# Re-planned opening of the gate projections: first-stage weight order, tile homes, and prefetch and split timing under manual scheduling

A Trainium2 kernel in Tile, reviewed for correctness before it was run.

## The reference

~~~python
import math
import jax, jax.numpy as jnp
from jax import lax
import numpy as np
D_MODEL = 1024
BATCH = 1
SEQ = 1024
DEPTH = 1
D_RNN = D_MODEL
RNN_HEADS = 8
RNN_BLOCK = D_RNN // RNN_HEADS
RNN_CONV = 4
RG_C = 8.0
ATT_HEADS = 8
HEAD_DIM = 128
ATT_WIDTH = ATT_HEADS * HEAD_DIM
Q_BLOCK = 128
D_FF = 3 * D_MODEL
FFN_CONV = 3
EPS = 1e-6
IN_SPLITS = (D_RNN, D_RNN, ATT_WIDTH, ATT_WIDTH, ATT_WIDTH, D_MODEL, D_MODEL)
D_IN = sum(IN_SPLITS)
kernel_name = "hybrid_rglru_stickbreak_adaln_convffn"
def rmsnorm(x, g):
    x32 = x.astype(jnp.float32)
    y = x32 * lax.rsqrt(jnp.mean(x32 * x32, axis=-1, keepdims=True) + EPS)
    return (y * g.astype(jnp.float32)).astype(x.dtype)
def causal_dwconv(x, w, b):
    k_w = w.shape[0]
    s = x.shape[1]
    xp = jnp.pad(x, ((0, 0), (k_w - 1, 0), (0, 0)))
    out = b + w[0] * xp[:, 0:s]
    for k in range(1, k_w):
        out = out + w[k] * xp[:, k:k + s]
    return out
def rg_lru(x, wa, ba, wx, bx, lam):
    b_, s_, c_ = x.shape
    xh = x.reshape(b_, s_, RNN_HEADS, RNN_BLOCK)
    r = jax.nn.sigmoid(jnp.einsum('bshi,hij->bshj', xh, wa).reshape(b_, s_, c_) + ba)
    i = jax.nn.sigmoid(jnp.einsum('bshi,hij->bshj', xh, wx).reshape(b_, s_, c_) + bx)
    log_a = -RG_C * r.astype(jnp.float32) * jax.nn.softplus(-lam.astype(jnp.float32))
    a = jnp.exp(log_a)
    mult = jnp.sqrt(-jnp.expm1(2.0 * log_a))
    u = mult * (i * x).astype(jnp.float32)
    def step(h, inp):
        a_t, u_t = inp
        h = a_t * h + u_t
        return h, h
    h0 = jnp.zeros((b_, c_), jnp.float32)
    _, hs = lax.scan(step, h0, (jnp.swapaxes(a, 0, 1), jnp.swapaxes(u, 0, 1)))
    return jnp.swapaxes(hs, 0, 1).astype(x.dtype)
def head_rmsnorm(x, g):
    return rmsnorm(x, g)
def stick_breaking_attention(q, k, v):
    b_, s_, h_, d_ = q.shape
    nb = s_ // Q_BLOCK
    scale = 1.0 / math.sqrt(d_)
    kh = jnp.transpose(k, (0, 2, 1, 3))
    vh = jnp.transpose(v, (0, 2, 1, 3))
    qb = jnp.transpose(q.reshape(b_, nb, Q_BLOCK, h_, d_), (1, 0, 3, 2, 4))
    key_pos = jnp.arange(s_)
    def one_block(args):
        q_blk, blk = args
        q_pos = blk * Q_BLOCK + jnp.arange(Q_BLOCK)
        mask = key_pos[None, :] < q_pos[:, None]
        z = jnp.einsum('bhqd,bhkd->bhqk', q_blk, kh).astype(jnp.float32) * scale
        log_beta = jax.nn.log_sigmoid(z)
        log_1mb = jnp.where(mask, log_beta - z, 0.0)
        suffix = lax.cumsum(log_1mb, axis=3, reverse=True) - log_1mb
        attn = jnp.where(mask, jnp.exp(log_beta + suffix), 0.0)
        return jnp.einsum('bhqk,bhkd->bhqd', attn.astype(v.dtype), vh)
    out = lax.map(one_block, (qb, jnp.arange(nb)))
    return jnp.transpose(out, (1, 0, 3, 2, 4)).reshape(b_, s_, h_ * d_)
def setup_inputs(seed: int = 0) -> dict:
    key = jax.random.key(seed)
    ks = jax.random.split(key, 24)
    n = jax.random.normal
    L, D = DEPTH, D_MODEL
    u = jax.random.uniform(ks[10], (L, D_RNN), minval=0.9, maxval=0.999)
    a0 = u ** (1.0 / RG_C)
    lam = jnp.log(a0) - jnp.log1p(-a0)
    return {
        "x": n(ks[0], (BATCH, SEQ, D), jnp.float32),
        "c": n(ks[1], (BATCH, D), jnp.float32),
        "ada_w": n(ks[2], (L, D, 6 * D), jnp.float32) * (0.5 * D ** -0.5),
        "ada_b": n(ks[3], (L, 6 * D), jnp.float32) * 0.01,
        "norm1_g": 1.0 + 0.05 * n(ks[4], (L, D), jnp.float32),
        "w_in": n(ks[5], (L, D, D_IN), jnp.float32) * D ** -0.5,
        "conv_w": n(ks[6], (L, RNN_CONV, D_RNN), jnp.float32) * RNN_CONV ** -0.5,
        "conv_b": n(ks[7], (L, D_RNN), jnp.float32) * 0.01,
        "rg_wa": n(ks[8], (L, RNN_HEADS, RNN_BLOCK, RNN_BLOCK), jnp.float32) * RNN_BLOCK ** -0.5,
        "rg_ba": n(ks[9], (L, D_RNN), jnp.float32) * 0.01,
        "rg_wx": n(ks[11], (L, RNN_HEADS, RNN_BLOCK, RNN_BLOCK), jnp.float32) * RNN_BLOCK ** -0.5,
        "rg_bx": n(ks[12], (L, D_RNN), jnp.float32) * 0.01,
        "rg_lambda": lam.astype(jnp.float32),
        "q_norm_g": 1.0 + 0.05 * n(ks[13], (L, HEAD_DIM), jnp.float32),
        "k_norm_g": 1.0 + 0.05 * n(ks[14], (L, HEAD_DIM), jnp.float32),
        "w_out": n(ks[15], (L, D, D), jnp.float32) * D ** -0.5,
        "norm2_g": 1.0 + 0.05 * n(ks[16], (L, D), jnp.float32),
        "ffn_up": n(ks[17], (L, D, 2 * D_FF), jnp.float32) * D ** -0.5,
        "ffn_conv_w": n(ks[18], (L, FFN_CONV, 2 * D_FF), jnp.float32) * FFN_CONV ** -0.5,
        "ffn_conv_b": n(ks[19], (L, 2 * D_FF), jnp.float32) * 0.01,
        "ffn_down": n(ks[20], (L, D_FF, D), jnp.float32) * D_FF ** -0.5,
    }
def reference(x, c, ada_w, ada_b, norm1_g, w_in, conv_w, conv_b, rg_wa, rg_ba, rg_wx, rg_bx,
              rg_lambda, q_norm_g, k_norm_g, w_out, norm2_g, ffn_up, ffn_conv_w, ffn_conv_b,
              ffn_down):
    b_, s_, d_ = x.shape
    cuts = np.cumsum(IN_SPLITS)[:-1].tolist()
    for l in range(DEPTH):
        mod = c @ ada_w[l] + ada_b[l]
        sh1, sc1, gt1, sh2, sc2, gt2 = [m[:, None, :] for m in jnp.split(mod, 6, axis=-1)]
        h = rmsnorm(x, norm1_g[l]) * (1.0 + sc1) + sh1
        p = h @ w_in[l]
        xr, yr, q, k, v, ga, gb = jnp.split(p, cuts, axis=-1)
        xr = causal_dwconv(xr, conv_w[l], conv_b[l])
        y_a = rg_lru(xr, rg_wa[l], rg_ba[l], rg_wx[l], rg_bx[l], rg_lambda[l]) * jax.nn.gelu(yr)
        q = head_rmsnorm(q.reshape(b_, s_, ATT_HEADS, HEAD_DIM), q_norm_g[l])
        k = head_rmsnorm(k.reshape(b_, s_, ATT_HEADS, HEAD_DIM), k_norm_g[l])
        v = v.reshape(b_, s_, ATT_HEADS, HEAD_DIM)
        y_b = stick_breaking_attention(q, k, v)
        mix = jax.nn.sigmoid(ga) * y_a + jax.nn.sigmoid(gb) * y_b
        x = x + gt1 * (mix @ w_out[l])
        h2 = rmsnorm(x, norm2_g[l]) * (1.0 + sc2) + sh2
        up = causal_dwconv(h2 @ ffn_up[l], ffn_conv_w[l], ffn_conv_b[l])
        g_ff, v_ff = jnp.split(up, 2, axis=-1)
        x = x + gt2 * ((jax.nn.gelu(g_ff) * v_ff) @ ffn_down[l])
    return x
_drawn_inputs = setup_inputs
def setup_inputs(seed=0):
    import zlib
    import numpy as np
    out = dict(_drawn_inputs(seed))
    spreads = {}
    factors = {'ada_b': 2.856,
     'conv_b': 5.451,
     'rg_ba': 64.0,
     'rg_bx': 25.317,
     'q_norm_g': 8.0,
     'k_norm_g': 8.0,
     'ffn_conv_b': 8.0}
    for name, (base, spread) in spreads.items():
        noise = np.random.default_rng([zlib.crc32(name.encode()), seed]).standard_normal(out[name].shape)
        drawn = base * np.exp(spread * noise) if base else spread * noise
        out[name] = __import__('jax').numpy.asarray(drawn.astype(out[name].dtype))
    for name, factor in factors.items():
        out[name] = (out[name] * factor).astype(out[name].dtype)
    return out
~~~

## The kernel before

This version passed the check below.

Parts that the change does not touch are left out, as marked.

~~~python
import math
from contextlib import ExitStack
import concourse.bass as bass
import concourse.tile as tile
from concourse import mybir
from concourse._compat import with_exitstack
from concourse.masks import make_identity
F32 = mybir.dt.float32
F32R = mybir.dt.float32r
I32 = mybir.dt.int32
BF16 = mybir.dt.bfloat16
AF = mybir.ActivationFunctionType
ALU = mybir.AluOpType
P = 128
S = 1024
D = 1024
NB = D // P
H2 = 512
HEADS = 8
DFF = 3072
NF = DFF // P
GRP = 6
EPS = 1e-6
RG_C = 8.0
COLS = [("g1", 8), ("cb", 8), ("ba", 8), ("bx", 8), ("lam", 8), ("g2", 8), ("gq", 1), ("gk", 1), ("cw", 32),
        ("ab", 48), ("fb", 48), ("fw", 144)]
RAWS = {"R": 3, "Q": 2, "a": 1, "d": 2}
AHEAD = 2000
@with_exitstack
def trunk(ctx, tc, x, x_t, c, cols, ada_t, w_in, rg_w, w_out, ffn_up, ffn_down, out):
# ... lines 31 to 37 left out
    cst = ctx.enter_context(tc.tile_pool(name="cst", bufs=1))
    A = ctx.enter_context(tc.tile_pool(name="A", bufs=32))
    B = ctx.enter_context(tc.tile_pool(name="B", bufs=8))
    W = ctx.enter_context(tc.tile_pool(name="W", bufs=2))
    def atile(name):
        return A.tile([P, H2], F32R, tag="a", name=name)
    def btile(name):
        return B.tile([P, S], F32, tag="b", name=name)
    def lo_of(out_, full, hi_):
        return tt(out=out_, in0=full, in1=hi_.bitcast(F32), op=ALU.subtract)
    ident = cst.tile([P, P], F32, name="ident")
    make_identity(nc, ident)
    sel = W.tile([P, 4, P], F32, tag="raw", name="sel").rearrange("p k m -> p (k m)")[:, :256].rearrange("p (a b) -> p a b", a=16)
# ... lines 51 to 53 left out
    selr = cst.tile([P, 16, 16], F32R, name="selr")
    nc.vector.tensor_copy(selr, sel)
    par = cst.tile([P, sum(k for _, k in COLS)], F32, name="par")
    nc.sync.dma_start(par, cols)
    mod = cst.tile([P, 48], F32, name="mod")
# ... lines 59 to 65 left out
    pp = one.enter_context(tc.tile_pool(name="m1p", bufs=1, space=bass.MemoryType.PSUM))
    cb = one.enter_context(tc.tile_pool(name="cb", bufs=1)).tile([P, D], F32, name="cb")
    gqs = cst.tile([P, 1], F32, name="gqs")
    def rsqrt(pool, src, p, n, scale, name):
        size = P if p < P else n
        m, r, t = (pool.tile([P, size], F32, tag=f"rs_{k}", name=f"{name}{k}", bufs=1)[:p, :n] for k in "mrt")
        y = pool.tile([P, size], I32, tag="rs_y", name=name + "y", bufs=1)[:p, :n]
# ... lines 73 to 82 left out
    s1 = cst.tile([P, NB], F32, name="s1")
    s2 = cst.tile([P, NB], F32, name="s2")
    sp8 = cst.tile([P, NB], F32, name="sp8")
    nsp8 = cst.tile([P, NB], F32, name="nsp8")
    def wsplit(w, j, n, name, ahead=AHEAD, lo_eng=None):
        kk = 4 // n
        parts = []
        with tc.high_priority(offset=ahead):
            for i in range(NB // kk):
                raw = W.tile([P, kk, n * P], F32, tag="raw", name=f"{name}r{i}", bufs=2)
                for b in range(n):
                    nc.sync.dma_start(raw[:, :, b * P:(b + 1) * P], w[j + b, :, kk * i:kk * i + kk, :])
                wh = W.tile([P, kk, n * P], F32R, tag="wh", name=f"{name}h{i}", bufs=4)
                wl = W.tile([P, kk, n * P], F32R, tag="wl", name=f"{name}l{i}", bufs=4)
# ... lines 97 to 105 left out
    def halves(t, hf):
        return t[:, hf * H2:(hf + 1) * H2]
    def gemm(acc, parts, hi, lo, hfs, ks=range(NB)):
        for k in ks:
            wh, wl = parts[k // 4]
# ... lines 111 to 113 left out
    def in_turn(F, tag, name, dt, n_w, n_f, count={}):
        n = count[tag] = count.get(tag, -1) + 1
        if n % (n_w + n_f) < n_w:
            return W.tile([P, H2], dt, tag=tag, name=name, bufs=n_w)
        return F.tile([P, H2], dt, tag=tag, name=name, bufs=n_f)
# ... lines 119 to 123 left out
    class Seven:
# ... lines 125 to 130 left out
        def part_tiles(self, f, n):
            if n == 5:
                return [self.F.tile([P, H2], F32R, tag=f"x1{a}", name=f"u{a}{f}_5", bufs=2) for a in "hl"]
            return [in_turn(self.F, f"w{a}", f"u{a}{f}_{n}", F32R, 4, 1, self.count) for a in "hl"]
        def parts_of(self, f, n, key, tiles=None):
            h_, l_ = tiles or self.part_tiles(f, n)
            split(self.raw[f, key], h_, l_)
            self.ups[f, n] = h_, l_
        def raw_tile(self, key, name):
            if key == "W":
                return W.tile([P, H2], F32, tag="raw", name=name, bufs=2)
            return self.F.tile([P, H2], F32, tag=f"raw{key}", name=name, bufs=RAWS[key])
# ... lines 143 to 145 left out
        def load(self, f, key, row, half):
            self.raw[f, key] = self.raw_tile(key, f"{key}{f}")
            nc.sync.dma_start(blk(self.raw[f, key]), self.piece(f, row, half))
        def add(self, f, key, row, half):
            nc.gpsimd.dma_start(blk(self.raw[f, key]), self.piece(f, row, half), accum_op=ALU.add)
        def x1(self, f):
            self.parts_of(f, 5, "R")
            self.add(f, "R", 0, 0)
        def x2(self, f):
            self.parts_of(f, 6, "R")
            self.add(f, "R", 0, 1)
        def x3(self, f):
            self.parts_of(f, 7, "Q")
        def x4(self, f):
# ... lines 160 to 163 left out
        def a12(self, f):
            self.parts_of(f, 2, "a")
        def a22(self, f):
            self.parts_of(f, 4, "d")
        def load_r(self, f):
            self.load(f, "R", 1, 0)
            self.add(f, "R", 1, 1)
        def load_q(self, f):
            self.load(f, "Q", 0, 0)
            if f < self.n_early:
                self.add(f, "Q", 1, 0)
        def load_a(self, f):
            if f >= self.n_early:
                self.load(f, "a", 0, 1)
        def load_d(self, f):
            self.load(f, "d", 1, 1)
        def load_yg(self, f):
            if f < self.n_early:
                self.begun_early[f] = btile(f"yg{f}")
                nc.sync.dma_start(self.begun_early[f], self.kept[f])
        def product(self, bank, f, n, first, last, ks=range(4)):
            w = self.ups[f, n] if ks[-1] < 3 else self.ups.pop((f, n))
            for k in ks:
                cols_ = slice(k * P, (k + 1) * P)
                for i, (a, b) in enumerate(((0, 0), (0, 1), (1, 0))):
                    mm(bank, w[a][:, cols_], self.Bm[n][b][k], start=(first and k == 0 and i == 0),
                       stop=(last and k == 3 and i == 2), skip_group_check=True)
        def plus_parts(self, dst, src, n, i, op):
            for part in self.Bm[n]:
                tt(out=dst, in0=src, in1=part[i].bitcast(F32), op=op)
                src = dst
        def keep(self, n, i, full, tile_):
            self.Bm[n][0][i], self.Bm[n][1][i] = tile_(f"b{n}h{i}"), tile_(f"b{n}l{i}")
            split(full, self.Bm[n][0][i], self.Bm[n][1][i])
        def begin(self, f):
            if f >= self.nf:
                return
            bx = self.bank(f"bx{f}")
            if f < self.n_early:
                yg = self.begun_early.pop(f)
                self.product(bx, f, 6, True, False)
                if f in self.stay:
                    yv = btile(f"yv{f}")
                else:
                    yv = self.F.tile([P, S], F32, tag="es", name=f"yv{f}", bufs=self.es_bufs)
                tt(out=halves(yv, 0), in0=bx, in1=halves(yg, 1), op=ALU.add)
            else:
                yg, yv = btile(f"yg{f}"), None
                self.product(bx, f, 1, True, False)
                nc.scalar.copy(halves(yg, 1), bx)
            self.begun[f] = bx, yg, yv
        def up(self, f, extra={}):
            early_n = self.n_early
            is_early = f < early_n
            bx, yg, yv = self.begun.pop(f)
            if yv is None:
                yv = btile(f"yv{f}")
            self.ys[f] = yg, yv
            p1, u, v = halves(yg, 1), halves(yv, 0), halves(yv, 1)
            by = self.bank(f"by{f}")
            steps = dict(enumerate(self.steps(f - 1) if f else [[]] * 5, 1))
            x1, x2, x3, x4, a11, a12, a22 = self.x1, self.x2, self.x3, self.x4, self.a11, self.a12, self.a22
            if not is_early:
                order = (7, 6, 2, 5, 0, 3, 4)
                todo = {1: [(a12, f)], 2: [(self.load_q, f + 2)], 3: [(a11, f + 1)], 4: [(x4, f), (x1, f + 1)],
                        5: [(a22, f), (self.load_r, f + 3), (self.load_a, f + 1)], 6: [(x3, f + 1), (self.load_d, f + 1)],
                        7: [(x2, f + 1)]}
            else:
                order = (7, 5, 0, 3, 4)
                if f + 1 < early_n:
                    todo = {1: [(x2, f + 1)], 2: [(x4, f)], 3: [(a22, f)] + [(x1, f + 2)] * (f + 2 < early_n), 4: [],
                            5: [(x3, f + 1)]}
                elif f + 1 < self.nf:
                    todo = {1: [(a11, f + 1)], 2: [(x4, f), (x1, f + 1)], 3: [(a22, f)], 4: [(x3, f + 1)], 5: [(x2, f + 1)]}
                else:
                    todo = {1: [], 2: [(x4, f)], 3: [(a22, f)], 4: []}
                todo[2] = todo[2] + [(self.load_yg, f + 2), (self.load_q, f + 2)]
                todo[3] = todo[3] + [(self.load_r, f + 3), (self.load_a, f + 1)]
                todo[4] = todo[4] + [(self.load_d, f + 1)]
            def total(dst, bank):
                if is_early:
                    tt(out=dst, in0=bank, in1=p1, op=ALU.add)
                else:
                    nc.scalar.copy(dst, bank)
            for slot, n in enumerate(order, 1):
                if n == 7:
# ... lines 250 to 268 left out
                elif n == 2:
                    tt(out=halves(yg, 0), in0=bz, in1=p1, op=ALU.add)
                elif n == 5:
                    total(v, bx)
                    tt(out=v, in0=by, in1=v, op=ALU.subtract)
                elif n == 3:
                    total(p1, bx)
                elif n == 4:
                    tt(out=u, in0=by, in1=u, op=ALU.subtract)
                for do in steps.get(slot, ()):
                    do()
                for do in extra.get(slot, ()):
                    do()
    ab1 = cst.tile([P, NB], F32, name="ab1")
    nc.vector.tensor_scalar_add(ab1, col("ab", 8, 8), 1.0)
    ada_rows = ada_t.rearrange("(n p) k -> n p k", p=P)
    def load_modulation(j):
        sc, sh = (F1.tile([P, D], F32, tag="es", name=f"ada{n}", bufs=4) for n in (8 + j, j))
        nc.sync.dma_start(sc, ada_rows[8 + j])
        nc.sync.dma_start(sh, ada_rows[j])
        return sc, sh
    def scale_shift(j, sc, sh):
        dot(sc, 8 + j)
        dot(sh, j)
        stt(out=s1[:, j:j + 1], in0=mod[:, 8 + j:9 + j], scalar=ab1[:, j:j + 1], in1=col("g1", j),
            op0=ALU.add, op1=ALU.mult)
        tt(out=mod[:, j:j + 1], in0=mod[:, j:j + 1], in1=col("ab", j), op=ALU.add)
    dram = ctx.enter_context(tc.tile_pool(name="dr", bufs=1, space=bass.MemoryType.DRAM))
    ybd = dram.tile([HEADS, P, S], F32, name="ybd")
    gbd = dram.tile([HEADS, P, S], F32, name="gbd")
    gad = dram.tile([HEADS, P, S], F32, name="gad")
    gts = dram.tile([2, D], F32, name="gts")
    rkd = dram.tile([HEADS, S], F32, name="rkd")
    x2d = dram.tile([NB, P, D], F32, name="x2d")
    b12d = dram.tile([4, P, H2], F32, name="b12d")
    yed = dram.tile([NF, P, S], F32, name="yed")
    td = dram.tile([NF, P, S], F32, name="td")
    ss = cst.tile([P, NB], F32, name="ss")
    begin_ = ExitStack()
    H1 = begin_.enter_context(tc.tile_pool(name="H1", bufs=24))
    F1 = begin_.enter_context(tc.tile_pool(name="F1", bufs=1))
    def h1tile(name, dt=F32R):
        return H1.tile([P, H2], dt, tag="h", name=name)
    def etile(name, dt=F32):
        return F1.tile([P, H2], dt, tag="e", name=name, bufs=3)
    def first_bank(name, count=[-1]):
        count[0] += 1
        return pp.tile([P, H2], F32, tag=("acc", "z", "tp")[count[0] % 3], name=name, bufs=2)
    def transposed(name, hf, j, count=[-1]):
        count[0] += 1
        px = pp.tile([P, H2], F32, tag=("st", "py")[count[0] % 2], name=name, bufs=1)
        for u in range(4):
            nc.tensor.transpose(px[:, u * P:(u + 1) * P], xr[4 * hf + u][:, j * P:(j + 1) * P], ident)
        return px
    def gate_steps(f):
        def finish(row):
# ... lines 325 to 329 left out
            act(y, y, AF.Sigmoid)
            nc.sync.dma_start((gbd if comp == 6 else gad)[h], y)
        return [[lambda: finish(0)], [lambda: finish(1)], [], [], []]
    PAIRS = ([((6, h), (6, h + 1)) for h in range(0, HEADS, 2)] + [((5, h), (5, h + 1)) for h in range(4, HEADS, 2)]
             + [((3, h), (2, h)) for h in range(2)])
    NP = len(PAIRS)
    first_kq = {}
    def pair_piece(f, row, half):
        comp, h = PAIRS[f][row]
        return w_in[comp * NB + h, :, 4 * half:4 * half + 4, :]
    gates = Seven(NP, NP, pair_piece, yed, first_bank, None, gate_steps)
    gates.stay = (NP - 2, NP - 1)
    gates.F, gates.es_bufs = F1, 4
    first_w = []
    turns1 = ([(f, 1) for f in range(5)] + [(f, 2) for f in range(5)]
              + [(5, 1), (6, 1), (5, 2), (7, 1), (6, 2), (7, 2)])
    raw_of = "WWRRRQQddWWdWdWd"
    with tc.manual_schedule():
        xr = [btile(f"xr{t}") for t in range(NB)]
        for k in range(4):
            for part, a in ((0, "h"), (1, "l")):
                gates.Bm[7][part][k] = atile(f"b7{a}{k}")
        ada, hn, hn1, loaded = {}, {}, {}, [0]
        def weights(n):
            for _ in range(n):
                gates.early_load(*turns1[loaded[0]], raw_of[loaded[0]])
                loaded[0] += 1
        def parts(q):
            f, n = turns1[q]
            gates.parts_of(f, n, n, (h1tile(f"uh{f}_1"), h1tile(f"ul{f}_1")) if n == 1 and f < 6 else None)
        def load_x(t):
            nc.sync.dma_start(xr[t], x[t * P:(t + 1) * P, :])
        def load_mod(j):
            if j < NB:
                ada[j] = load_modulation(j)
        def squares(t):
            junk = F1.tile([P, D], BF16, tag="x1h", name=f"junk1_{t}", bufs=2)
            act(junk, xr[t], AF.Square, accum_out=ss[:, t:t + 1])
        def norm(hf):
            ts = range(4 * hf, 4 * hf + 4)
            r = rsqrt(F1, ss[:, 4 * hf:4 * hf + 4], P, 4, 1.0 / D, f"r1_{hf}")
            for i, t in enumerate(ts):
                if i % 2:
                    act(xr[t], xr[t], AF.Identity, scale=r[:, i:i + 1])
                else:
                    tsc(out=xr[t], in0=xr[t], scalar1=r[:, i:i + 1], scalar2=None, op0=ALU.mult)
        def modulated(px, j, *dsts):
            for dst in dsts:
                act(dst, px, AF.Identity, bias=mod[:, j:j + 1], scale=s1[:, j:j + 1])
        def channels(j):
            px = transposed(f"px{j}_0", 0, j)
            n, i = (1, j) if j < 4 else (2, j - 4)
            for part, a in ((0, "h"), (1, "l")):
                gates.Bm[n][part][i] = atile(f"b{n}{a}{i}")
            hn[j] = etile(f"hn{j}")
            modulated(px, j, gates.Bm[n][0][i], hn[j])
            lo_of(gates.Bm[n][1][i], hn.pop(j), gates.Bm[n][0][i])
        def early(f, n, ks=range(4)):
            if n == 1 and ks[0] == 0:
                gates.banks_of[f] = first_bank(f"e{f}")
            bank = gates.banks_of[f]
            gates.product(bank, f, n, n == 1, n == 2, ks)
            if ks[-1] == 3:
                es = etile(f"es{f}_{n}")
                nc.scalar.copy(es, bank)
                nc.sync.dma_start(halves(yed[f], 2 - n), es)
        def second_half(i):
            modulated(transposed(f"px{i}_1", 1, i), i, b12[i])
            nc.sync.dma_start(b12d[i], b12[i])
            modulated(transposed(f"px{4 + i}_1", 1, 4 + i), 4 + i, b22[i])
            t3[i] = etile(f"t3_{i}")
            tt(out=t3[i], in0=b12[i], in1=b22[i], op=ALU.subtract)
            gates.plus_parts(t2s[i], t3[i], 1, i, ALU.subtract)
            stt(out=b12[i], in0=t2s[i], scalar=-1.0, in1=b22[i], op0=ALU.mult, op1=ALU.subtract)
            split(t3[i], gates.Bm[7][0][i], gates.Bm[7][1][i])
        def t4(i):
            t4s[i] = t2s[i] if i < 3 else etile("t4_3")
            gates.plus_parts(t4s[i], t2s[i], 2, i, ALU.add)
        def keep(n, i):
            src, tile_ = {6: (t2s, h1tile), 5: (b12, h1tile), 3: (b22, atile), 4: (t4s, h1tile)}[n]
            gates.keep(n, i, src[i], tile_)
        after = [[(0, 1, (0,)), (1, 1, (0,))],
                 [(0, 1, (1,)), (1, 1, (1,)), (2, 1, (0, 1)), (3, 1, (0, 1))],
                 [(0, 1, (2,)), (1, 1, (2,)), (2, 1, (2,)), (3, 1, (2,)), (4, 1, (0, 1, 2))],
                 [(f, 1, (3,)) for f in range(5)],
                 [(0, 2, (0,)), (1, 2, (0,)), (2, 2, (0,))],
                 [(0, 2, (1,)), (1, 2, (1,)), (2, 2, (1,)), (3, 2, (0, 1)), (4, 2, (0, 1))],
                 [(f, 2, (2,)) for f in range(5)], [(f, 2, (3,)) for f in range(5)]]
        splits = [(2, 3), (4,), (5, 6), (7,), (8, 9), (10,), (), (11, 12)]
        fetch = {0: [lambda: load_mod(2), lambda: weights(3)], 1: [lambda: load_mod(3), lambda: weights(2)],
                 2: [lambda: load_mod(4), lambda: weights(1)], 3: [lambda: load_mod(5), lambda: load_x(4), lambda: weights(2)],
                 4: [lambda: load_mod(6), lambda: load_x(5), lambda: load_x(6)],
                 5: [lambda: load_mod(7), lambda: load_x(7), lambda: gates.load_r(0)],
                 6: [lambda: weights(1), lambda: gates.load_q(0)], 7: [lambda: weights(2), lambda: gates.load_r(1)]}
        nc.sync.dma_start(cb, c.broadcast_to((P, D)))
        load_mod(0)
        for t in range(4):
            load_x(t)
        weights(2)
        load_mod(1)
        weights(2)
        scale_shift(0, *ada.pop(0))
        for t in range(4):
            squares(t)
        norm(0)
        parts(0)
        channels(0)
        parts(1)
        scale_shift(1, *ada.pop(1))
        channels(1)
        for j in range(NB):
            for do in fetch[j]:
                do()
            for q in splits[j]:
                parts(q)
            for f, n, ks in after[j]:
                early(f, n, ks)
            if j + 2 < NB:
                scale_shift(j + 2, *ada.pop(j + 2))
                channels(j + 2)
            if j == 5:
                for t in range(4, NB):
                    squares(t)
            if j == 6:
                norm(1)
        b22, b12, t2s = ([h1tile(f"n{n}_{i}", F32) for i in range(4)] for n in (22, 12, 2))
        t3, t4s = [None] * 4, [None] * 4
        plan = {0: [lambda: weights(1), lambda: gates.x1(0), lambda: gates.load_d(0)], 1: [lambda: gates.load_q(1), lambda: gates.load_yg(0)],
                2: [lambda: gates.x3(0)], 3: [lambda: gates.load_r(2)],
                4: [lambda: gates.x2(0)] + [lambda i=i: keep(6, i) for i in range(4)] + [lambda: gates.x1(1)],
                5: [lambda: gates.load_yg(1), lambda: keep(5, 0), lambda: keep(5, 1)]}
        for s_ in range(6):
            early(*turns1[10 + s_])
            if s_ < 4:
                second_half(s_)
            if 13 + s_ < len(turns1):
                parts(13 + s_)
            for do in plan[s_]:
                do()
        gates.begin(0)
        for i in range(4):
            keep(3, i)
        gates.up(0, {1: [lambda: keep(5, 2), lambda: keep(5, 3), lambda: t4(0)],
                     2: [lambda: t4(1), lambda: t4(2), lambda: keep(4, 0)], 3: [lambda: t4(3), lambda: keep(4, 1), lambda: keep(4, 2), lambda: keep(4, 3)]})
        for f in range(1, NP - 1):
            gates.up(f)
        b12r, v_raw = [None] * 4, []
        def load_b12(i):
            b12r[i] = gates.raw_tile("RRQQ"[i], f"b12r{i}")
            nc.sync.dma_start(b12r[i], b12d[i])
        def keep_b12(i):
            gates.Bm[7][0][i], gates.Bm[7][1][i] = atile(f"b12h{i}"), atile(f"b12l{i}")
            split(b12r[i], gates.Bm[7][0][i], gates.Bm[7][1][i])
        def first_load(i):
            v_raw.append(W.tile([P, 2, 2 * P], F32, tag="raw", name=f"wv0r{i}", bufs=2))
            for b in range(2):
                nc.sync.dma_start(v_raw[-1][:, :, b * P:(b + 1) * P], w_in[4 * NB + b, :, 2 * i:2 * i + 2, :])
        def first_part(i):
            first_w.append(tuple(W.tile([P, 2, 2 * P], F32R, tag=f"w{a}", name=f"wv0{a}{i}", bufs=4) for a in "hl"))
            split(v_raw[i], *first_w[i])
        gates.up(NP - 1, {1: [lambda: first_load(0), lambda: load_b12(0), lambda: load_b12(1), lambda: first_load(1)],
                          2: [lambda: load_b12(2), lambda: load_b12(3), lambda: keep_b12(0), lambda: first_part(0), lambda: first_load(2)],
                          4: [lambda: first_part(1), lambda: first_load(3), lambda: keep_b12(1), lambda: keep_b12(2)],
                          5: [lambda: keep_b12(3), lambda: first_part(2), lambda: first_part(3)]})
        for do in sum(gate_steps(NP - 1), []):
            do()
    hi = [[gates.Bm[1][0][k], gates.Bm[7][0][k]] for k in range(4)] + [[gates.Bm[2][0][k], gates.Bm[3][0][k]] for k in range(4)]
    lo = [[gates.Bm[1][1][k], gates.Bm[7][1][k]] for k in range(4)] + [[gates.Bm[2][1][k], gates.Bm[3][1][k]] for k in range(4)]
    begin_.close()
    m1 = one.enter_context(tc.tile_pool(name="m1", bufs=1, reuse_waits="tile"))
    lam = col("lam", 0, 8)
    tu = cst.tile([P, NB], F32, name="tu")
    ts_ = cst.tile([P, NB], F32, name="ts_")
    tz = cst.tile([P, NB], F32, name="tz")
# ... lines 504 to 506 left out
    nc.vector.reciprocal(ts_, ts_)
    tt(out=ts_, in0=ts_, in1=tu, op=ALU.mult)
    tt(out=tz, in0=ts_, in1=ts_, op=ALU.mult)
    nc.vector.memset(tu, 1.0 / 17)
    for m in (15, 13, 11, 9, 7, 5, 3, 1):
        tt(out=tu, in0=tu, in1=tz, op=ALU.mult)
        nc.vector.tensor_scalar_add(tu, tu, 1.0 / m)
    tt(out=tu, in0=tu, in1=ts_, op=ALU.mult)
    tsc(out=tz, in0=lam, scalar1=-1.0, scalar2=0.0, op0=ALU.mult, op1=ALU.max)
    stt(out=sp8, in0=tu, scalar=2.0, in1=tz, op0=ALU.mult, op1=ALU.add)
    nc.vector.tensor_scalar_mul(sp8, sp8, RG_C)
    nc.vector.tensor_scalar_mul(nsp8, sp8, -1.0)
    nc.vector.tensor_scalar_mul(gqs, col("gq"), 1.0 / math.sqrt(P))
    mix = []
    def proj(comp, h, evac):
        if (comp, h) in first_kq:
# ... lines 523 to 525 left out
            return
        parts = wsplit(w_in, comp * NB + h, 1, f"w{comp}_{h}")
        for hf in range(2):
            acc = pp.tile([P, H2], F32, tag="acc", name=f"acc{comp}_{h}_{hf}", bufs=2)
            gemm({hf: acc}, parts, hi, lo, (hf,))
            with tc.high_priority(offset=AHEAD):
                evac(hf, acc)
    def pre(name):
        return m1.tile([P, H2], F32, tag="pre", name=name, bufs=4)
    def prr(name):
        return m1.tile([P, H2], F32R, tag="prr", name=name, bufs=4)
    def squares(st, base, hf, acc, nm):
        sh, sq, sl_ = prr(f"sh{nm}"), pre(f"sq{nm}"), prr(f"sl{nm}")
        act(sh, acc, AF.Square)
        act(sq, acc, AF.Square)
        lo_of(sl_, sq, sh)
        for s_ in (sh, sl_):
            for t in range(4):
                row = base + 4 * hf + t
                mm(st, selr[:, row], s_[:, t * P:(t + 1) * P], start=(row == 0 and s_ is sh),
                   stop=(row == 15 and s_ is sl_))
    def qk(h):
        st = pp.tile([P, H2], F32, tag="st", name=f"st{h}", bufs=1)[:16, :P]
        kg = [None, None]
        def evac_k(hf, acc):
            kg[hf] = pre(f"kg{h}_{hf}")
            act(kg[hf], acc, AF.Identity, scale=col("gk"))
            squares(st, 0, hf, acc, f"k{h}_{hf}")
        qh = B.tile([P, S], F32R, tag="b", name=f"qh{h}")
        ql = B.tile([P, S], F32R, tag="b", name=f"ql{h}")
        def evac_q(hf, acc):
            act(halves(qh, hf), acc, AF.Identity, scale=gqs)
            stt(out=halves(ql, hf), in0=acc, scalar=gqs, in1=halves(qh, hf).bitcast(F32),
                op0=ALU.mult, op1=ALU.subtract)
            squares(st, 8, hf, acc, f"q{h}_{hf}")
        proj(3, h, evac_k)
        proj(2, h, evac_q)
        with tc.high_priority(offset=AHEAD):
            r16 = rsqrt(m1, st, 16, P, 1.0 / P, f"r{h}")
            ptr = pp.tile([P, H2], F32, tag="st", name=f"rt{h}", bufs=1)[:, :16]
            nc.tensor.transpose(ptr, r16, ident[:16, :16])
            rkq = m1.tile([P, 24], F32, tag="rkq", name=f"rkq{h}", bufs=2)
# ... lines 568 to 570 left out
            kh = B.tile([P, S], F32R, tag="b", name=f"kh{h}")
            kl = B.tile([P, S], F32R, tag="b", name=f"kl{h}")
            for hf in range(2):
                rb = m1.tile([P, H2], F32, tag="prr", name=f"rb{h}_{hf}", bufs=4)
                nc.sync.dma_start(rb, halves(rkd[h:h + 1], hf).broadcast_to((P, H2)))
                tt(out=kg[hf], in0=rb, in1=kg[hf], op=ALU.mult)
                nc.scalar.copy(halves(kh, hf), kg[hf])
                lo_of(halves(kl, hf), kg[hf], halves(kh, hf))
        return qh, ql, kh, kl, rkq
    def values(h):
        parts = wsplit(w_in, 4 * NB + h, 2, f"wv{h}") if h else first_w
        vh = m1.tile([P, NB, 2 * P], F32R, tag="vh", name=f"vh{h}")
        vl = m1.tile([P, NB, 2 * P], F32R, tag="vl", name=f"vl{h}")
        for tq in range(4):
            hf = tq // 2
            acc = pp.tile([P, H2], F32, tag="acc", name=f"accv{h}_{tq}", bufs=2)
            for k in range(NB):
                wh, wl = parts[k // 2]
                for t in range(2):
                    ts_ = slice((tq % 2 * 2 + t) * P, (tq % 2 * 2 + t + 1) * P)
                    for i, (r, w) in enumerate(((hi, wh), (hi, wl), (lo, wh))):
                        mm(acc[:, t * 2 * P:(t + 1) * 2 * P], r[k][hf][:, ts_], w[:, k % 2],
                           start=(k == 0 and i == 0 and t == 0),
                           stop=(k == NB - 1 and i == 2 and t == 1), skip_group_check=True)
            with tc.high_priority(offset=AHEAD):
                sl = slice(2 * tq, 2 * tq + 2)
                src = acc.rearrange("p (t d) -> p t d", t=2)
                nc.scalar.copy(vh[:, sl], src)
                lo_of(vl[:, sl], src, vh[:, sl])
        return vh, vl
    def attention(h, y, qh, ql, kh, kl, rkq, vt):
        vh, vl = vt
        d0 = (h % 2) * P
        for g in range(NB // 2):
            nslab = (2 * g + 5) // 4
            ah = [m1.tile([P, 4, 2, P], F32R, tag="ah", name=f"ah{h}_{g}_{i}", bufs=2) for i in range(nslab)]
            al = [m1.tile([P, 4, 2, P], F32R, tag="al", name=f"al{h}_{g}_{i}", bufs=2) for i in range(nslab)]
            for e in range(2):
                qb = 2 * g + e
                wd = (qb + 1) * P
                qs = slice(qb * P, (qb + 1) * P)
                right = None
                for i in range((qb + 4) // 4 - 1, -1, -1):
                    k0 = i * H2
                    n = min(H2, wd - k0)
                    last = right is None
                    z = pp.tile([P, H2], F32, tag="z", name=f"z{h}_{qb}_{i}", bufs=2)
                    mm(z[:, :n], qh[:, qs], kh[:, k0:k0 + n], start=True, stop=False)
                    mm(z[:, :n], qh[:, qs], kl[:, k0:k0 + n], start=False, stop=False)
                    mm(z[:, :n], ql[:, qs], kh[:, k0:k0 + n], start=False, stop=True)
                    beta = m1.tile([P, H2], F32, tag="beta", name=f"beta{h}_{qb}_{i}", bufs=3)
                    st = m1.tile([P, H2 + 1], F32, tag="st", name=f"stk{h}_{qb}_{i}", bufs=3)
# ... lines 623 to 628 left out
                    if last:
                        nc.gpsimd.memset(st[:, n:n + 1], 1.0)
                    else:
                        nc.gpsimd.tensor_copy(st[:, n:n + 1], right)
                    rev = st[:, 0:n][:, ::-1]
                    nc.vector.tensor_tensor_scan(out=rev, data0=rev, data1=rev,
                                                 initial=1.0 if last else right,
                                                 op0=ALU.mult, op1=ALU.bypass)
                    right = st[:, 0:1]
                    last_tt = tt(out=beta[:, :n], in0=beta[:, :n], in1=st[:, 1:n + 1], op=ALU.mult)
                    nk = n // P
                    tp = pp.tile([P, H2], F32, tag="tp", name=f"tp{h}_{qb}_{i}", bufs=2)
# ... lines 641 to 643 left out
                    nc.scalar.copy(ah[i][:, :nk, e], src)
                    lo_of(al[i][:, :nk, e], src, ah[i][:, :nk, e])
            ada = m1.tile([P, D], F32, tag="ada", name=f"ada{h}_{g}")
            nc.sync.dma_start(ada, ada_rows[16 + 4 * h + g])
            with tc.issue_after(last_tt.ins):
                modulate(ada, 16 + 4 * h + g)
            py = pp.tile([P, H2], F32, tag="py", name=f"py{h}_{g}", bufs=1)
            nkb = 2 * g + 2
# ... lines 652 to 657 left out
    def gate_row(i):
        n = (16, 40)[i]
        ptr = pp.tile([P, H2], F32, tag="st", name=f"gt{i}p", bufs=1)[:NB, :P]
        nc.tensor.transpose(ptr, mod[:, n:n + 8], ident)
        row = m1.tile([P, P], F32, tag="rs_m", name=f"gt{i}r")[:NB]
        nc.vector.tensor_copy(row, ptr)
        nc.sync.dma_start(gts[i].rearrange("(t p) -> t p", p=P), row)
    def gate_a(h):
        def evac_g(hf, acc):
            g = m1.tile([P, H2], F32, tag="ga", name=f"ga{h}_{hf}", bufs=2)
# ... lines 668 to 670 left out
    for h in range(HEADS):
        y = m1.tile([P, S], F32, tag="y", name=f"yb{h}", bufs=2)
        sg = m1.tile([P, S], F32, tag="sg", name=f"sg{h}", bufs=2)
# ... lines 674 to 688 left out
    fps = banks.enter_context(tc.tile_pool(name="fps", bufs=2, space=bass.MemoryType.PSUM))
    def acc_tile(name):
        return fps.tile([P, S], F32, tag="acc", name=name, bufs=3)
    m3 = ctx.enter_context(tc.tile_pool(name="m3", bufs=2, side="right"))
    wo = [[None, None] for _ in range(NB)]
    with ExitStack() as both:
        wo1 = both.enter_context(tc.tile_pool(name="wo1", bufs=1))
        def wo_rows(k, tags=None):
            h_, l_ = [], []
            for hf in range(2):
                raw = W.tile([P, H2], F32, tag="raw", name=f"wor{k}_{hf}", bufs=2)
                nc.sync.dma_start(raw, w_out[k * P:(k + 1) * P, hf * H2:(hf + 1) * H2])
                for lst, nm in ((h_, "h"), (l_, "l")):
                    if tags:
                        tag, n = tags[len(h_) + len(l_)]
                        lst.append(m2.tile([P, H2], F32R, tag=tag, name=f"wo{nm}{k}_{hf}", bufs=n))
                    else:
                        lst.append(wo1.tile([P, H2], F32R, tag=f"wo{nm}{k}_{hf}", name=f"wo{nm}{k}_{hf}"))
# ... lines 707 to 709 left out
        m2 = both.enter_context(tc.tile_pool(name="m2", bufs=2))
# ... lines 711 to 715 left out
        def t2(tag, h, hf, dt=F32, bufs=2):
            return m2.tile([P, H2], dt, tag=tag, name=f"{tag}{h}_{hf}", bufs=bufs)
# ... lines 718 to 721 left out
        def lru_head(h):
            acc = proj2(0, h)
            raw = m2.tile([P, 2, P], F32, tag="rg", name=f"rg{h}")
            nc.sync.dma_start(raw, rg_w[h])
            gh = m2.tile([P, 2, P], F32R, tag="rgh", name=f"rgh{h}")
            gl = m2.tile([P, 2, P], F32R, tag="rgl", name=f"rgl{h}")
# ... lines 728 to 741 left out
            for hf in range(2):
# ... lines 743 to 745 left out
                for i, (b, nm, lst) in enumerate((("ba", "r", rs), ("bx", "i", is_))):
                    pg = fps.tile([P, H2], F32, tag="px", name=f"pg{h}_{hf}_{b}", bufs=2)
# ... lines 748 to 785 left out
        gt1 = wo1.tile([P, D], F32, name="gt1", bufs=1)
# ... lines 787 to 816 left out
        def out_block(t):
# ... lines 818 to 827 left out
            for nf in range(2):
                og = m2.tile([P, H2], F32, tag="hs", name=f"og{t}_{nf}")
# ... lines 830 to 833 left out
            junk = m2.tile([P, D], BF16, tag="hs", name=f"junk2_{t}")
            ss = m3.tile([P, 1], F32, tag="ss", name=f"ss2_{t}")
# ... lines 836 to 840 left out
        def normed(hf, j, dsts):
            px = fps.tile([P, H2], F32, tag="px", name=f"px2{hf}_{j}", bufs=2)
# ... lines 843 to 862 left out
        EARLY = 6
        cs = {}
        fu = Seven(NF, EARLY, lambda f, row, half: ffn_up[f + NF * row, :, 4 * half:4 * half + 4, :], yed, bank_tile,
                   lambda name: fps.tile([P, H2], F32, tag="px", name=name, bufs=2), conv_steps)
# ... lines 867 to 869 left out
        for n, j0 in ((1, 0), (2, 4)):
            for i in range(4):
                h_, l_ = atile(f"b{n}h{i}"), atile(f"b{n}l{i}")
                hn = m3.tile([P, H2], F32, tag="hn", name=f"hn0_{j0 + i}", bufs=3)
# ... lines 874 to 882 left out
    H = ctx.enter_context(tc.tile_pool(name="H", bufs=24, reuse_waits="tile"))
    F = ctx.enter_context(tc.tile_pool(name="F", bufs=1, reuse_waits="tile"))
    def htile(name, dt=F32R):
        return H.tile([P, H2], dt, tag="h", name=name)
    fu.F = F
    def early(f, n):
        if n == 1:
            fu.banks_of[f] = bank_tile(f"e{f}"), F.tile([P, S], F32, tag="es", name=f"es{f}", bufs=3)
# ... lines 891 to 896 left out
    t4s = [F.tile([P, H2], F32, tag="raw", name=f"t4_{i}", bufs=4) for i in range(4)]
# ... lines 898 to 905 left out
    def second_half(i):
        normed(1, i, (b12[i],))
        normed(1, 4 + i, (b22[i],))
        t3[i] = m3.tile([P, H2], F32, tag="hn", name=f"t3_{i}", bufs=3)
        tt(out=t3[i], in0=b12[i], in1=b22[i], op=ALU.subtract)
        fu.plus_parts(t2s[i], t3[i], 1, i, ALU.subtract)
        stt(out=b12[i], in0=t2s[i], scalar=-1.0, in1=b22[i], op0=ALU.mult, op1=ALU.subtract)
    def t4(i):
        fu.plus_parts(t4s[i], t2s[i], 2, i, ALU.add)
    def early_part(q):
# ... lines 916 to 932 left out
    with tc.manual_schedule():
# ... lines 934 to 946 left out
        gt2 = F.tile([P, D], F32, tag="es", name="gt2", bufs=3)
# ... lines 948 to 977 left out
        fps = ctx.enter_context(tc.tile_pool(name="dps", bufs=4, space=bass.MemoryType.PSUM, reuse_waits="tile"))
# ... lines 979 to 986 left out
        for g0 in range(0, NF, GRP):
            final = g0 + GRP == NF
            for hf in range(2):
                ts_of = range(4 * hf, 4 * hf + 4)
                accs = {t: fps.tile([P, S], F32, tag="d", name=f"ad{t}_{g0}", bufs=4) for t in ts_of}
# ... lines 992 to 1004 left out
                else:
                    for i in range(GRP):
# ... lines 1007 to 1014 left out
                        elif g0 + 2 * GRP == NF and hf and i == GRP - 1:
                            for t in range(NB):
                                xt = F.tile([P, S], F32, tag="es", name=f"x3_{t}", bufs=3)
# ... lines 1018 to 1045 left out
def kernel(**inputs):
# ... lines 1047 to 1050 left out
    for name, a in lay_out(inputs).items():
        arrays[f"in_{name}_dram"] = a
        args.append(nc.dram_tensor(f"in_{name}_dram", a.shape, mybir.dt.from_np(a.dtype), kind="ExternalInput").ap())
    args.append(nc.dram_tensor("out_0_dram", (1, S, D), F32, kind="ExternalOutput").ap())
# ... lines 1055 to 1059 left out
~~~

## The change

The change reorders the first manually scheduled stage so that the modulation and `x` loads and the normalised channels run further ahead of the matrix products that need them. The full-precision modulated activations of the first half now stay in the `H1` slots as `t2s` and `t4s`. The later Winograd sums can then use them directly instead of rebuilding them from their high and low parts. The turn list, raw-buffer letters, prefetch list and split list are re-planned to match, and `keep(3, i)` and the `t4` sums move earlier.

~~~diff
--- before.py
+++ after.py
@@ -340,24 +340,27 @@
     gates = Seven(NP, NP, pair_piece, yed, first_bank, None, gate_steps)
     gates.stay = (NP - 2, NP - 1)
     gates.F, gates.es_bufs = F1, 4
     first_w = []
-    turns1 = ([(f, 1) for f in range(5)] + [(f, 2) for f in range(5)]
-              + [(5, 1), (6, 1), (5, 2), (7, 1), (6, 2), (7, 2)])
-    raw_of = "WWRRRQQddWWdWdWd"
+    turns1 = ([(f, 1) for f in range(5)] + [(f, 2) for f in range(4)]
+              + [(5, 1), (4, 2), (6, 1), (5, 2), (7, 1), (6, 2), (7, 2)])
+    raw_of = "WWRRRQQddaWWaddW"
     with tc.manual_schedule():
         xr = [btile(f"xr{t}") for t in range(NB)]
         for k in range(4):
             for part, a in ((0, "h"), (1, "l")):
                 gates.Bm[7][part][k] = atile(f"b7{a}{k}")
-        ada, hn, hn1, loaded = {}, {}, {}, [0]
+        first_parts = [[h1tile(f"u{a}{f}_1") for a in "hl"] for f in range(4)]
+        b22, t2s, b12, t4s = ([h1tile(f"n{n}_{i}", F32) for i in range(4)] for n in (22, 2, 12, 4))
+        t3 = [None] * 4
+        ada, loaded = {}, [0]
         def weights(n):
             for _ in range(n):
                 gates.early_load(*turns1[loaded[0]], raw_of[loaded[0]])
                 loaded[0] += 1
         def parts(q):
             f, n = turns1[q]
-            gates.parts_of(f, n, n, (h1tile(f"uh{f}_1"), h1tile(f"ul{f}_1")) if n == 1 and f < 6 else None)
+            gates.parts_of(f, n, n, first_parts[f] if n == 1 and f < 4 else None)
         def load_x(t):
             nc.sync.dma_start(xr[t], x[t * P:(t + 1) * P, :])
         def load_mod(j):
             if j < NB:
@@ -376,15 +379,15 @@
         def modulated(px, j, *dsts):
             for dst in dsts:
                 act(dst, px, AF.Identity, bias=mod[:, j:j + 1], scale=s1[:, j:j + 1])
         def channels(j):
-            px = transposed(f"px{j}_0", 0, j)
             n, i = (1, j) if j < 4 else (2, j - 4)
             for part, a in ((0, "h"), (1, "l")):
                 gates.Bm[n][part][i] = atile(f"b{n}{a}{i}")
-            hn[j] = etile(f"hn{j}")
-            modulated(px, j, gates.Bm[n][0][i], hn[j])
-            lo_of(gates.Bm[n][1][i], hn.pop(j), gates.Bm[n][0][i])
+            modulated(transposed(f"px{j}_0", 0, j), j, gates.Bm[n][0][i], (t2s, t4s)[n - 1][i])
+        def rest(j):
+            n, i = (1, j) if j < 4 else (2, j - 4)
+            lo_of(gates.Bm[n][1][i], (t2s, t4s)[n - 1][i], gates.Bm[n][0][i])
         def early(f, n, ks=range(4)):
             if n == 1 and ks[0] == 0:
                 gates.banks_of[f] = first_bank(f"e{f}")
             bank = gates.banks_of[f]
@@ -398,80 +401,84 @@
             nc.sync.dma_start(b12d[i], b12[i])
             modulated(transposed(f"px{4 + i}_1", 1, 4 + i), 4 + i, b22[i])
             t3[i] = etile(f"t3_{i}")
             tt(out=t3[i], in0=b12[i], in1=b22[i], op=ALU.subtract)
-            gates.plus_parts(t2s[i], t3[i], 1, i, ALU.subtract)
+            tt(out=t2s[i], in0=t3[i], in1=t2s[i], op=ALU.subtract)
             stt(out=b12[i], in0=t2s[i], scalar=-1.0, in1=b22[i], op0=ALU.mult, op1=ALU.subtract)
             split(t3[i], gates.Bm[7][0][i], gates.Bm[7][1][i])
+            keep(3, i)
         def t4(i):
-            t4s[i] = t2s[i] if i < 3 else etile("t4_3")
-            gates.plus_parts(t4s[i], t2s[i], 2, i, ALU.add)
+            dst = t4s[i] if i < 3 else etile("t4_3")
+            tt(out=dst, in0=t2s[i], in1=t4s[i], op=ALU.add)
+            t4s[i] = dst
         def keep(n, i):
             src, tile_ = {6: (t2s, h1tile), 5: (b12, h1tile), 3: (b22, atile), 4: (t4s, h1tile)}[n]
             gates.keep(n, i, src[i], tile_)
         after = [[(0, 1, (0,)), (1, 1, (0,))],
                  [(0, 1, (1,)), (1, 1, (1,)), (2, 1, (0, 1)), (3, 1, (0, 1))],
-                 [(0, 1, (2,)), (1, 1, (2,)), (2, 1, (2,)), (3, 1, (2,)), (4, 1, (0, 1, 2))],
-                 [(f, 1, (3,)) for f in range(5)],
-                 [(0, 2, (0,)), (1, 2, (0,)), (2, 2, (0,))],
-                 [(0, 2, (1,)), (1, 2, (1,)), (2, 2, (1,)), (3, 2, (0, 1)), (4, 2, (0, 1))],
-                 [(f, 2, (2,)) for f in range(5)], [(f, 2, (3,)) for f in range(5)]]
-        splits = [(2, 3), (4,), (5, 6), (7,), (8, 9), (10,), (), (11, 12)]
-        fetch = {0: [lambda: load_mod(2), lambda: weights(3)], 1: [lambda: load_mod(3), lambda: weights(2)],
-                 2: [lambda: load_mod(4), lambda: weights(1)], 3: [lambda: load_mod(5), lambda: load_x(4), lambda: weights(2)],
-                 4: [lambda: load_mod(6), lambda: load_x(5), lambda: load_x(6)],
-                 5: [lambda: load_mod(7), lambda: load_x(7), lambda: gates.load_r(0)],
-                 6: [lambda: weights(1), lambda: gates.load_q(0)], 7: [lambda: weights(2), lambda: gates.load_r(1)]}
+                 [(f, 1, (2,)) for f in range(4)], [(f, 1, (3,)) for f in range(4)],
+                 [(0, 2, (0,)), (1, 2, (0,)), (4, 1, range(4)), (2, 2, (0,))],
+                 [(0, 2, (1,)), (1, 2, (1,)), (2, 2, (1,)), (3, 2, (0, 1))],
+                 [(f, 2, (2,)) for f in range(4)] + [(5, 1, range(4))], [(f, 2, (3,)) for f in range(4)]]
+        splits = [(2, 3), (), (4, 5), (6, 7), (8,), (9,), (), ()]
+        fetch = [[lambda: load_mod(3), lambda: weights(2)], [lambda: load_mod(4), lambda: load_x(4), lambda: weights(2)],
+                 [lambda: load_mod(5), lambda: load_x(5), lambda: load_x(6)],
+                 [lambda: load_mod(6), lambda: load_x(7), lambda: weights(2)],
+                 [lambda: load_mod(7), lambda: weights(1), lambda: gates.load_r(0)],
+                 [lambda: weights(1), lambda: gates.load_q(0)], [lambda: gates.load_r(1), lambda: weights(1)],
+                 [lambda: weights(2), lambda: gates.load_q(1)]]
         nc.sync.dma_start(cb, c.broadcast_to((P, D)))
         load_mod(0)
         for t in range(4):
             load_x(t)
         weights(2)
         load_mod(1)
         weights(2)
+        load_mod(2)
         scale_shift(0, *ada.pop(0))
         for t in range(4):
             squares(t)
         norm(0)
+        channels(0)
         parts(0)
-        channels(0)
+        rest(0)
         parts(1)
         scale_shift(1, *ada.pop(1))
         channels(1)
         for j in range(NB):
             for do in fetch[j]:
                 do()
+            if j + 2 < NB:
+                scale_shift(j + 2, *ada.pop(j + 2))
+                channels(j + 2)
+            if j + 1 < NB:
+                rest(j + 1)
             for q in splits[j]:
                 parts(q)
             for f, n, ks in after[j]:
                 early(f, n, ks)
-            if j + 2 < NB:
-                scale_shift(j + 2, *ada.pop(j + 2))
-                channels(j + 2)
-            if j == 5:
+            if j == 3:
                 for t in range(4, NB):
                     squares(t)
-            if j == 6:
+            if j == 4:
                 norm(1)
-        b22, b12, t2s = ([h1tile(f"n{n}_{i}", F32) for i in range(4)] for n in (22, 12, 2))
-        t3, t4s = [None] * 4, [None] * 4
-        plan = {0: [lambda: weights(1), lambda: gates.x1(0), lambda: gates.load_d(0)], 1: [lambda: gates.load_q(1), lambda: gates.load_yg(0)],
-                2: [lambda: gates.x3(0)], 3: [lambda: gates.load_r(2)],
-                4: [lambda: gates.x2(0)] + [lambda i=i: keep(6, i) for i in range(4)] + [lambda: gates.x1(1)],
-                5: [lambda: gates.load_yg(1), lambda: keep(5, 0), lambda: keep(5, 1)]}
+        plan = {0: [lambda: weights(1), lambda: gates.x1(0), lambda: gates.load_yg(0)], 1: [lambda: gates.load_d(0), lambda: gates.x1(1)],
+                2: [lambda: gates.x3(0), lambda: gates.load_yg(1)], 3: [lambda: gates.load_r(2), lambda: gates.x2(0)],
+                4: [lambda i=i: keep(6, i) for i in range(4)],
+                5: [lambda: t4(0), lambda: t4(1), lambda: t4(2), lambda: t4(3), lambda: keep(5, 0), lambda: keep(5, 1)]}
+        parts(10)
+        parts(11)
         for s_ in range(6):
             early(*turns1[10 + s_])
             if s_ < 4:
                 second_half(s_)
-            if 13 + s_ < len(turns1):
-                parts(13 + s_)
+                parts(12 + s_)
             for do in plan[s_]:
                 do()
         gates.begin(0)
-        for i in range(4):
-            keep(3, i)
-        gates.up(0, {1: [lambda: keep(5, 2), lambda: keep(5, 3), lambda: t4(0)],
-                     2: [lambda: t4(1), lambda: t4(2), lambda: keep(4, 0)], 3: [lambda: t4(3), lambda: keep(4, 1), lambda: keep(4, 2), lambda: keep(4, 3)]})
+        keep(5, 2)
+        keep(5, 3)
+        gates.up(0, {1: [lambda: keep(4, 0)], 2: [lambda: keep(4, 1), lambda: keep(4, 2)], 3: [lambda: keep(4, 3)]})
         for f in range(1, NP - 1):
             gates.up(f)
         b12r, v_raw = [None] * 4, []
         def load_b12(i):
~~~

## The check

The check is the build for the chip, then a run in the instruction-level simulator with its race detector on. The run must end, and the outputs must be finite and agree with the reference within bounds. The ways it can end:

A. it passes
B. a data race: two accesses to the same memory (SBUF, PSUM or DRAM) that nothing orders, a PSUM bank conflict among them
C. a semaphore race: a wait that different increments can meet, or an increment or clear that is not ordered with a wait and can change what the wait sees
D. deadlock or hang: instructions wait on each other for ever, whether the build finds the cycle, the simulator stops, or the run times out
E. NaN or inf turns up in an output or on the way
F. wrong values: finite, but they differ from the reference by more than the check allows
G. a read of memory that was never written or still holds another tile's data, or an access out of bounds
H. the build refuses the kernel: no space, an operand or instruction that the hardware rules do not allow, or a check of the builder such as low-precision accumulation
I. the chip stops the program with an error

## The review, before the run

**H1 slots (24, tag "h").** `first_parts` takes 8, and `b22`, `t2s`, `b12`, `t4s` take 16, which is exactly 24.
- `keep(6, i)` needs 8 more. The `first_parts` tiles have their last product in `after[3]`, so 8 are free.
- At `plan[5]`, `t4(0..3)` frees the four `t2s` and `t4s[3]` (its sum goes to `etile("t4_3")`). `b22` was freed by `keep(3, i)` inside `second_half`. That gives 9 free.
- The four `keep(5, i)` take 8 and free the four `b12`, leaving 5.
- The four `keep(4, i)` run 5→3, +1, →2, +1, →1, +1, →0. It fits exactly, and the e-slot for `t4_3` is what makes it fit.

**A slots (32).** `Bm[7]`, `Bm[1]`, `Bm[2]` and `Bm[3]` take 8 each, 32 in all. Moving `keep(3, i)` earlier is safe.

**Weight part tiles (4 in W, 1 in F1).** There are now 12 `in_turn` tiles from `turns1` instead of 10.
- After `parts(7)` all four W slots are live, and `parts(8)` takes F1.
- `parts(9)` needs a W slot, and `(4, 1, range(4))` in `after[4]` freed one.
- At the end of `s_ = 3`, W holds (6,2), (0,7), (7,2) and (0,6), exactly four. The first F1 tile is free before `parts(13)` reuses that slot.
- The shifted rotation is harmless in `up`, where at most about three such tiles live together.

**Raw buffers.**
- `d`: q7, q8, then q13, q14. `load_d(0)` follows `parts(13)`.
- `a`: q9 is split at j=5 and q12 is loaded at `fetch[6]`.
- W: q10 and q11 are split before q15 is loaded.
- R: q2–q4, then `load_r(0..2)`. Q: q5, q6, then `load_q(0)` and `load_q(1)`.
- All counts stay within 3/2/1/2 and 2 for W.

**Modulation buffers ("es", 4).** `load_mod(2)` is now written before `scale_shift(0)`, so six tiles are requested against four slots. The sync queue must wait for the dots of `ada[0]`. Those dots need only `cb` and the first modulation loads, both issued earlier, so there is no cycle. The earlier version did the same kind of thing: its q11 load into `d` preceded `parts(7)` in code order with both `d` slots live, and it passed.

**PSUM.** `first_bank` gives e0..e7 the tags acc, z, tp, acc, z, tp, acc, z. At j=6, e0..e5 are all open, two per tag. e6 and e7 reuse the banks of closed e0 and e1. Transposes keep `st` and `py`. The partial-sum read into `es` before the n=2 products was already there, and Tile orders it.

**Product coverage and readiness.** Every (f,1) and (f,2) covers k 0..3 once, and only the first n=1 product starts the bank. `rest(j+1)` runs one iteration before `after[j+1]` needs that channel. Every `parts(q)` follows its load, and the weight loads sum to 16.

**Ordering of values.** `rest` reads `t2s`/`t4s` before `second_half` and `t4` overwrite them. `keep(6)` precedes `t4`, `b12` is final before `keep(5)`, and `keep(4, 3)` precedes product 4. `yed[0]` is complete before `load_yg(0)`, and the B slots of `xr[0..3]` are free after the px7_0 transposes. `squares(4..7)` follow the load of x7, and `norm(1)` precedes the second-half transposes.

**Numerics.** `t3 - t2s` replaces subtracting the high and low parts of the same value. Equal or slightly better.

**Space: the least trusted place.** The letter `a` was unused by the gates before, so F1 gains a `rawa` tag of 2 KiB per partition. From the visible tiles the stage rises from about 224,700 to about 226,700 bytes per partition. The unchanged FFN stage (H 48 KiB, F 48 KiB, m3, the common pools) comes to about 226,800 and already built. The new stage should fit, though omitted lines make the margin thin.

Chances: A 80, B 3, C 1, D 6, E 1, F 2, G 2, H 5, I 0.

Forecast: A.

## The result

The version passed the check.

## An earlier try

An earlier version of this change deadlocked:

~~~text
DeadlockException: Deadlock detected!
Tile e2_6_566 (needed by I-567, InstDMACopy from kernel.py::145) is waiting for a slot of tag 'raw' of pool 'W' (bufs=2); all of that tag's slots are held by e2_4_424, e2_5_533.
Tile es3_2_592 (needed by I-593, InstTensorCopy from kernel.py::397) is waiting for a slot of tag 'e' of pool 'F1' (bufs=3); all of that tag's slots are held by es0_2_574, es1_2_580, es2_2_586.
If the tiles on a line above must be live at the same time, raise bufs= for their tag or give some of them another tag.
  line 1062, in kernel: with tile.TileContext(nc, schedule_with_timeline_sim=True) as tc:
~~~

From that version to this one:

~~~diff
--- before.py
+++ after.py
@@ -337,19 +337,19 @@
     def pair_piece(f, row, half):
         comp, h = PAIRS[f][row]
         return w_in[comp * NB + h, :, 4 * half:4 * half + 4, :]
     gates = Seven(NP, NP, pair_piece, yed, first_bank, None, gate_steps)
     gates.stay = (NP - 2, NP - 1)
     gates.F, gates.es_bufs = F1, 4
     first_w = []
     turns1 = ([(f, 1) for f in range(5)] + [(f, 2) for f in range(4)]
               + [(5, 1), (4, 2), (6, 1), (5, 2), (7, 1), (6, 2), (7, 2)])
-    raw_of = "WWRRRQQddWWdWdWd"
+    raw_of = "WWRRRQQddaWWaddW"
     with tc.manual_schedule():
         xr = [btile(f"xr{t}") for t in range(NB)]
         for k in range(4):
             for part, a in ((0, "h"), (1, "l")):
                 gates.Bm[7][part][k] = atile(f"b7{a}{k}")
         first_parts = [[h1tile(f"u{a}{f}_1") for a in "hl"] for f in range(4)]
         b22, t2s, b12, t4s = ([h1tile(f"n{n}_{i}", F32) for i in range(4)] for n in (22, 2, 12, 4))
         t3 = [None] * 4
         ada, loaded = {}, [0]
~~~

## Which parts matter

Each of these was run through the same check:

- the change without its part at lines 359 to 380 (from `gates.parts_of(f, n, n, (h1tile(f"uh{f}_1"), h1tile(f"ul{f}_1")) if n `) of the kernel before: passed the check

## Why

**The raw buffers.** The earlier try decides this place. It differs only in `raw_of`, and it deadlocked. `weights` loads `turns1` in order: entries 0–3 before the loop, 4–5 at j=0, 6–7 at j=1, 8–9 at j=3, 10 at j=4, 11 at j=5, 12 at j=6, 13–14 at j=7, and 15 in `plan[0]`.

In the failed try, entries 10, 12 and 14 all had the letter W, for (4,2), (5,2) and (6,2). By the tile names these are e2_4, e2_5 and e2_6. In code order:
1. the load of e2_6, in `fetch[7]`;
2. the four `es` copies and their `yed` stores, in `after[7]`;
3. `parts(10)`, which releases e2_4, after the loop;
4. `parts(12)`, which releases e2_5, at `s_ = 0`.

So e2_6 waits for a release written after it. es3_2 is the fourth copy on a tag of three. It needs the store of es0_2, es1_2 or es2_2 to finish, and those stores are issued from sync after the e2_6 load. The split in `parts(10)` is written after the es3_2 copy. If the load is on sync, and the split has an instruction on ScalarE behind that copy, the circle closes. Both message lines fit this. The bodies of `early_load` and `split` are left out, so those two links are inferred.

With `"WWRRRQQddaWWaddW"`, no raw load in the loop over `j` or in `plan` is written before the split that frees its slot.
- Entries 13 and 14 go to `d`, freed by `parts(7)` at j=3 and `parts(8)` at j=4.
- Entry 12 goes to `a`, freed by `parts(9)` at j=5.
- Entry 15 goes to W, after `parts(10)`.
- `load_d(0)` in `plan[1]` follows `parts(13)`.

**A load that is still ahead of its release.** `load_mod(2)` is written before `scale_shift(0, *ada.pop(0))`, with six tiles asked for on four `es` slots. Going by their calls (the body of `dot` is left out), the dots it waits for need `cb` and the first modulation loads, all issued earlier. Nothing seen there lies behind the blocked load, and the build found no circle.

**H1.** After `keep(6, i)`, 20 of 24 slots are held: `t2s`, `t4s`, `b12` and the eight new parts. The `t4` calls free five, the `keep(5, i)` calls take eight and free four, and the four `keep(4, i)` calls then end at exactly zero free. This works because `dst = t4s[i] if i < 3 else etile("t4_3")` moves one tile out. With `t4s[3]` kept in H1, `keep(4, 3)` would need two slots and find one, and the `Bm` tiles hold theirs well past `gates.up(0)`, which needs the new pair: a likely deadlock, not run.

**Values.** `rest(j + 1)` is written before `early` reads that channel's low part, and before `second_half` overwrites `t2s[i]` and `t4` overwrites `t4s[i]`. Placing `rest(i)` after `second_half(i)` would make the low part from the wrong sum (not run).

**Banks.** Six `first_bank` slots hold e0 to e5. e6 and e7 open at `s_ = 1` and `s_ = 3`, after `after[7]` has closed e0 and e1.

**The part left out.** Going by line numbers, that run restored the old `parts_of` line and the leading `px = transposed(...)` line, and it passed. So `first_parts` is not needed for correctness here, nor is dropping that line. No run tests `t4_3`, the place of `load_mod(2)` or the new `rest` order separately.

## On a chip

Nothing shown ran on a chip. The Trainium skill's page "DMA: Bandwidth & Descriptors" says that an accumulating DMA can lose another write to the same bytes when no semaphore wait separates them. The loads followed by `accum_op=ALU.add` therefore rest on Tile's waits, and whether the new order is faster is also open.

## The review in hindsight

The forecast was right. The deciding step was the raw-buffer count: "`d`: q7, q8, then q13, q14. `load_d(0)` follows `parts(13)`" and "q10 and q11 are split before q15 is loaded". The W tag is where the earlier try failed, and the `d` count covers q14, the load that was blocked there. The slot counts for H1 and the weight parts agree with the code as well.

The space argument has a gap. The review named space the least trusted place, with about 226,700 bytes against another stage's 226,800, and never named a limit. The estimate lies above the roughly 208 KiB usable that the Trainium skill's SBUF page gives, so only the comparison with a stage that had already built carried the point.

The review also did not count the `e` tag in `after[7]`, where four copies share three slots and depend on sync stores queued behind the loads of `fetch[7]`. By the partly inferred account above, that coupling turned a late release into a deadlock in the earlier try. For `load_mod(2)` it did ask the right question: what the releasing instructions need, and where that lies in the queue.

## What to carry to other kernels

When loads move earlier under a manual schedule, write down for each load which earlier tile must give up its slot and where that release stands in code order. If the release comes later, follow what it needs, the earlier instructions on its own engine included: if any of that waits for something queued behind the blocked load, such as a store, the circle closes. Recount every small rotating tag when a turn list is reordered, because a letter string made for the old order can deadlock with the new one.
